# A change to a kernel

A Trainium2 kernel in raw Bass. Each change is traced through the code before it is run; then its result is given, and at the end why.

## The inputs

From the reference program:

~~~python
D_MODEL = 1024
BATCH = 1
SEQ = 256
DEPTH = 1
HEAD_DIM = 64
NSA_HEADS = D_MODEL // (2 * HEAD_DIM)
NSA_KV_GROUPS = max(1, NSA_HEADS // 4)
NSA_HPG = NSA_HEADS // NSA_KV_GROUPS
NSA_CMP_LEN = 32
NSA_CMP_STRIDE = 16
NSA_CMP_HID = 128
NSA_SEL_BLOCK = 64
NSA_SEL_TOP = 16
NSA_WINDOW = 512
NSA_Q_CHUNK = 64
MOBA_HEADS = D_MODEL // (2 * HEAD_DIM)
MOBA_BLOCK = 256
MOBA_TOP = 3
MOBA_Q_CHUNK = 32
N_EXPERTS = 32
TOP_K = 4
D_FF = 1024
SWIGLU_LIMIT = 7.0
SWIGLU_ALPHA = 1.702
MOE_BLOCK = 128
EPS = 1e-6
NEG = -1e30
FORCE_SCORE = 1e4
NSA_W = NSA_HEADS * HEAD_DIM
NSA_KV_W = NSA_KV_GROUPS * HEAD_DIM
MOBA_W = MOBA_HEADS * HEAD_DIM
MIX_W = NSA_W + MOBA_W
IN_WIDTHS = (NSA_W, NSA_KV_W, NSA_KV_W, NSA_KV_W, NSA_KV_W, NSA_KV_W, NSA_KV_W,
             3 * NSA_HEADS, MOBA_W, MOBA_W, MOBA_W)
IN_W = sum(IN_WIDTHS)
_gather_blocks = jax.vmap(jax.vmap(lambda blocks, idx: blocks[idx]))
DEPTH_2 = 2
N_META = 16
N_MIXERS = 2
SB_HEADS = 16
Q_BLOCK = 128
LRU_BLOCKS = 8
def setup_inputs(seed=0):
    out = dict(first_inputs(seed))
    for name, value in second_inputs(seed + 1).items():
        if name != "x":
            out[name + "_2"] = value
    return out
def setup_inputs(seed=0):
    import zlib
    import numpy as np
    out = dict(_drawn_inputs(seed))
    spreads = {}
    factors = {'ada_b': 2.932,
     'ln1_g': 8.0,
     'ln2_g': 4.435,
     'nsa_q_gain': 8.0,
     'nsa_k_gain': 8.0,
     'nsa_cmp_pos': 3.545,
     'moba_q_gain': 8.0,
     'moba_k_gain': 8.0,
     'router_b': 3.46,
     'exp_b1': 8.0,
     'exp_b2': 42.502,
     'norm_mix_2': 3.074,
     'lru_conv_b_2': 49.584,
     'lru_b_rg_2': 200.0,
     'lru_b_ig_2': 163.539,
     'norm_final_2': 23.533,
     'norm_mlp_2': 6.531}
    for name, (base, spread) in spreads.items():
        noise = np.random.default_rng([zlib.crc32(name.encode()), seed]).standard_normal(out[name].shape)
        drawn = base * np.exp(spread * noise) if base else spread * noise
        out[name] = jnp.asarray(drawn.astype(out[name].dtype))
    for name, factor in factors.items():
        out[name] = (out[name] * factor).astype(out[name].dtype)
    return out
~~~

## The kernel

This version passes the check below. Parts that the changes do not touch are left out, as marked.

~~~python
from contextlib import ExitStack
import numpy as np
import concourse.bass as bass
from concourse import mybir
F32 = mybir.dt.float32
BF16 = mybir.dt.bfloat16
I32 = mybir.dt.int32
ALU = mybir.AluOpType
ACT = mybir.ActivationFunctionType
AX = mybir.AxisListType
ds = bass.ds
P = 128
D = 1024
C = D // P
T = 256
META = 16
TT = META + T
DH = 64
EXPERTS = 32
CAP = 64
CHUNKS = T // CAP
TOP_K = 4
FF = 1024
EPS = 1e-6
FAR = 1e33
NEG = -1e30
LARGEST = 3e38
FLAT = 30.0
RING = 4
SLOT = 4096
ARENA = 32544
IN_CHUNKS = [(0, 512), (512, 512), (1024, 280), (1304, 512), (1816, 512), (2328, 512)]
IN_W = 2840
Z_KC, Z_VC, Z_KS, Z_VS, Z_KW, Z_VW, Z_G, Z_QM, Z_KM, Z_VM = 512, 640, 768, 896, 1024, 1152, 1280, 1304, 1816, 2328
HEAD_NORMS = {0: (0, 8, 0), 1: (Z_KS, 2, 8), 2: (Z_KW, 2, 10), 3: (Z_QM, 8, 12), 4: (Z_KM, 8, 20)}
HEAD_STATS = 28
A_LOADS = ([("mod", 0, 0), ("mod", 0, 1), ("in", 0, 0), ("mod", 0, 2), ("mod", 0, 3)]
           + [("in", 0, 1), ("in", 0, 2), ("ada", 1, 0), ("ada", 1, 1), ("in", 0, 3), ("ada", 1, 2), ("in", 0, 4),
              ("ada", 1, 3), ("in", 0, 5), ("cmp", 0, 0)] + [("ada", 2, k) for k in range(4)] + [("wout", 0, h) for h in range(2)])
A_CMP, A_N = A_LOADS.index(("cmp", 0, 0)), len(A_LOADS)
LATE_PARTS = (0, 1, 4, 7)
MOD_BANK, MOD_TURN_BANK = (6, 7, 7), (5, 7, 7)
B_LOADS = ([("qkv", 0, c) for c in range(6)] + [("wo", 0, c) for c in range(2)]
           + [("up", 0, c) for c in range(8)] + [("down", 0, c) for c in range(8)]
           + [("lin", 0, c) for c in range(3)] + [("gates", 0, 0), ("lin", 0, 3)] + [("lout", 0, c) for c in range(2)]
           + [("up", 1, c) for c in range(8)] + [("down", 1, c) for c in range(8)])
# ... lines 47 to 53 stand in the diff
PC_CONVB, PC_BRG, PC_BIG, PC_LAM, PC_NMIX, PC_NMLP, PC_NFIN, PC_GAIN, PC_POS = 128, 136, 144, 152, 160, 176, 192, 200, 204
PARAM_ROWS = (104, 108)
PARAMS = ([("ada_b", 8, 48), ("ln1_g", 56, 8), ("ln2_g", 64, 8), ("lru_conv_w_2", 72, 32)],
          [("lru_conv_b_2", 0, 8), ("lru_b_rg_2", 8, 8), ("lru_b_ig_2", 16, 8), ("lru_lambda_2", 24, 8),
           ("norm_mix_2", 32, 16), ("norm_mlp_2", 48, 16), ("norm_final_2", 64, 8),
           ("nsa_cmp_pos", 76, 32)])
GAINS = ("nsa_q_gain", "nsa_k_gain", "moba_q_gain", "moba_k_gain")
M_SH1, M_SC1, M_G1, M_SH2, M_SC2, M_G2 = 0, 8, 16, 24, 32, 40
N_QKV, N_WO, N_UP0, N_DOWN0, N_LIN, N_GIN, N_GATE, N_LOUT, N_UP1, N_DOWN1 = 0, 24, 32, 64, 72, 80, 81, 104, 112, 144
N_GIN1 = N_GATE + 16
UNITS = 12
SCATTER_ORDER = (0, 4, 1, 5, 2, 6, 3, 7)
FINAL_ORDER = (0, 4, 2, 6, 1, 5, 3, 7)
SCORES = 768
def slot_amounts(loads, first, amount):
    amount, out = list(amount), []
    for n, (kind, *_) in enumerate(loads):
        r = (first + n) % RING
        amount[r] += 16 * DMAS_OF.get(kind, 1)
        out.append((r, amount[r]))
    return out, amount
A_AT, A_AMOUNT = slot_amounts(A_LOADS, 0, [0] * RING)
B_AT, _ = slot_amounts(B_LOADS, A_N, [n + 16 * EXPERTS for n in A_AMOUNT])
def a_freed(n):
    kind, layer, c = A_LOADS[n]
    if (kind, c) == ("in", 0):
        return "in_first", 1
    if (kind, layer) == ("ada", 1):
        return "mod_added", c + 1
    return {"mod": ("mod_parts", c + 1), "ada": ("mod_parts", 4 * layer + c + 1), "in": ("z_done", 2 * (c + 1)),
            "cmp": ("cmp_hidden", 1), "wout": ("wout_done", 4 * (c + 1))}[kind]
def pass_freed(p, part):
    return ("w1_parts", p * 4 + (part + 1)) if part < 4 else ("w2_parts", p * 2 + (part - 3))
DOWN_PRODUCTS = ((("tokens", 0, 0), ("weights", 0, 0)), (("sum", 1), ("sum", 1)), (("sum", 2), ("sum", 2)),
                 (("sum", 0), ("sum", 0)), (("tokens", 0, 1), ("weights", 1, 0)), (("tokens", 1, 1), ("sum", 3)),
                 (("sum", 3), ("weights", 1, 1)))
FREED = (1, 2, 4, 8, 9, 10, 11)
def b_freed(n):
    kind, layer, c = B_LOADS[n]
    if kind == "down" and c % 4 < 3:
        return "down_parts", 6 * layer + 3 * (c // 4) + c % 4 + 1
    if kind == "down" and layer == 1:
        return "final_done", 7 * (c // 4 + 1)
    if kind == "down":
        return "chunk_done", N_DOWN0 + 4 * (c // 4 + 1)
    if kind == "gates":
        return "chunk_done", N_GATE + 16
    if kind == "lin" and c >= 2:
        return "chunk_done", N_GIN1 - 1 + 4 * (c - 1)
    first = {"qkv": N_QKV, "wo": N_WO, "lin": N_LIN, "lout": N_LOUT, "up": (N_UP0, N_UP1)[layer]}[kind]
    return "chunk_done", first + 4 * (c + 1)
def value_bank(n):
    return 6 + n % 2
def first_token(norm_number):
    return META if norm_number >= 3 else 0
def slope(head):
    return 2.0 ** -(head + 1)
class Chain:
    def __init__(self, eng, sem):
        self.eng, self.sem, self.n, self.base = eng, sem, 0, 0
    def link(self, ins):
        ins.then_inc(self.sem, 1)
        self.n += 1
        self.eng.wait_ge(self.sem, self.base + self.n)
class Area:
    def __init__(self, arena, at=0):
        self.arena, self.at = arena, at
    def take(self, *shape, dt=F32):
        size = int(np.prod(shape))
        words = size if dt in (F32, I32) else (size + 1) // 2
        part = self.arena[:, self.at:self.at + words]
        self.at += words
        assert self.at <= ARENA, self.at
        if dt != F32:
            part = part.bitcast(dt)
        names = "abcd"[:len(shape)]
        if len(shape) > 1:
            part = part.rearrange(f"p ({' '.join(names)}) -> p {' '.join(names)}",
                                  **{n: s for n, s in zip(names[1:], shape[1:])})
        return part
class Memory:
    def __init__(self, nc, ctx):
# ... lines 136 to 138 left out
        self.xT = sb("xT", [P, C, TT])
        self.hn = sb("hn", [P, C, TT])
        self.sq = sb("sq", [P, C, TT])
        self.rstd = sb("rstd", [P, TT])
        self.root = sb("root", [P, TT])
        self.prm = sb("prm", [P, 256])
        self.modT = sb("modT", [P, 48])
        self.ident = sb("ident", [P, P])
        self.ones = sb("ones", [P, P])
        self.eps = sb("eps", [P, 1])
        self.affine = sb("affine", [P, C])
        self.rw = sb("rw", [P, C, EXPERTS])
        self.rb = sb("rb", [1, EXPERTS])
        self.passes = sb("passes", [1, 1], I32)
        self.table = sb("table", [1, 2, 64], I32)
        self.lasts = sb("lasts", [1, EXPERTS], I32)
        self.ps = ctx.enter_context(nc.psum_tensor("ps", [P, 8, 512], F32))
        arena = sb("arena", [P, ARENA])
        a = Area(arena)
        self.x_tok = a.take(2, D)
        self.meta_tok = a.take(D)
        early_end = a.at
        self.params = a.take(2, P)
        self.cond = a.take(C)
        self.sig = a.take(C)
        self.condR = a.take(C, 32)
        self.modrow = a.take(512)
        self.gain8 = a.take(4)
        self.dist = a.take(384)
        self.cdist = a.take(2, 16)
        self.cmask = a.take(8, 2, 16)
        self.cbias = a.take(8, 2, 16)
        self.bias = a.take(4, SCORES)
        self.qT = a.take(2, 4, T)
        self.kA = a.take(2, T)
        self.kM = a.take(4, T)
        self.vcz = a.take(2, DH)
        self.cpz = a.take(8, P)
        self.probs0 = a.take(SCORES)
        self.PT = a.take(2, 2, 512)
        z_at = a.at
        self.z = a.take(2, IN_W)
        self.zsq = a.take(2, 512)
        self.ss = a.take(2, HEAD_STATS)
        self.hroot = a.take(2, HEAD_STATS)
        self.hrstd = a.take(2, HEAD_STATS)
        self.gates = a.take(2, 24)
        self.twice = a.take(2, 4, P)
        self.hid = a.take(P)
        self.hid2 = a.take(P)
        self.hidT = a.take(P)
        self.cw2 = a.take(2, DH)
        self.kcn = a.take(2, DH)
        self.kcz = a.take(2, 16)
        self.cstat = a.take(8)
        self.cs = a.take(16, 16)
        self.ce = a.take(16, 16)
        self.cmx = a.take(4, 16)
        self.fac = a.take(3, 8)
        self.sums = a.take(3, 4)
        self.nmax = a.take(3, 4)
        self.OT = a.take(C, T)
        early_all = a.at
        self.modacc = self.OT.rearrange("p c t -> p (c t)")
        a = Area(arena, ARENA - 864)
        self.eye4 = a.take(EXPERTS)
        self.sh_in = a.take(EXPERTS)
        self.sh_logit = a.take(EXPERTS)
        self.part = a.take(T)
        self.sh_row = a.take(512)
        self.diag = self.zsq.rearrange("p t (a d) -> p (t a) d", a=4)
        self.rw_sh = self.twice.rearrange("p t g d -> p (t g d)")[:, 0:C * EXPERTS].rearrange("p (c e) -> p c e", c=C)
        self.blk = Area(arena).take(2, 16, CAP)
        a = Area(arena)
        self.scores = a.take(2, SCORES)
        self.probs12 = a.take(2, SCORES)
        assert a.at <= early_end
        def spare(tile):
            return tile[:].rearrange("p c t -> p (c t)")
        self.y, self.selz, self.sg, self.act = (spare(self.sq)[:, 512 * n:512 * n + 512] for n in range(4))
        self.sel = spare(self.sq)[:, 2048:2176].rearrange("p (t n) -> p t n", t=2)
        self.selz = self.selz.rearrange("p (t n) -> p t n", t=2)
# ... lines 221 to 232 stand in the diff
        self.repl = a.take(2, 8)
        self.pick = a.take(2, EXPERTS)
        self.ew = a.take(2, EXPERTS)
        self.nbig = a.take(2)
        self.gsum = a.take(2)
        self.upper = a.take(P)
        self.key = a.take(2, CHUNKS * EXPERTS)
        self.wt = a.take(2, CHUNKS * EXPERTS)
        self.plan = a.take(6, EXPERTS)
# ... lines 242 to 248 stand in the diff
        self.seen = a.take(1)
        bias_at = ARENA - 864 - 2 * D
        w2_at = bias_at - 2 * SLOT
        held_at = w2_at - sum(words for _, words in HELD)
        assert a.at <= held_at
        a = Area(arena, held_at)
        self.held = [a.take(words) for _, words in HELD]
        self.w2 = a.take(2, SLOT)
        assert early_all <= bias_at - 2 * FF
        self.b1 = Area(arena, bias_at - 2 * FF).take(2, FF)
        a = Area(arena, bias_at)
        self.b2 = a.take(D)
        self.b1parts = a.take(2, FF, dt=BF16)
        a = Area(arena)
        self.bq = a.take(C, TT)
        self.bk = a.take(C, TT)
        self.bv = a.take(C, TT)
        self.vtok = a.take(3, D)
        self.bO = a.take(C, TT)
        self.za = a.take(3, 2, 432)
        self.sp = a.take(2, 2, 432)
        self.w = a.take(2, 2, 432)
        self.lower = a.take(P)
        self.mones = a.take(P)
        self.bmask = a.take(432, dt=BF16)
        self.identb = a.take(P, dt=BF16)
        a = Area(arena)
        self.mlp = a.take(32, TT)
        relu_at = a.at
        self.relu = a.take(8, TT)
        self.out_tok = Area(arena, relu_at).take(2, D)
        self.asum = a.take(4, 16, P)
        self.wsum = a.take(2, 4, 4, 256)
        self.ytok = a.take(2, D)
        self.fgain = a.take(D)
        self.part1 = a.take(256)
        self.part2 = a.take(256)
        self.part3 = a.take(256)
        self.ysq = spare(self.sq)[:, 0:2 * D].rearrange("p (t n) -> p t n", t=2)
        self.yss = a.take(2, 3)
        self.ysum = a.take(2)
        assert a.at <= ARENA
        a = Area(arena)
        self.gx = a.take(C, TT)
        self.g3 = a.take(C, TT)
        self.rec = a.take(C, TT + 4)
        self.u = a.take(C, TT)
        self.r = a.take(C, TT)
        self.ig = a.take(C, TT)
        self.la = a.take(C, TT)
        self.am = a.take(C, TT)
        self.th = a.take(C, TT)
        self.hs = a.take(C, TT)
        self.lamc = a.take(4, C)
    def bank(self, b):
        return self.ps[:, b, :]
    def token_sum(self, c):
        return self.ps[:, 4 + c // 2, T * (c % 2):T * (c % 2) + T]
CMP_DVE = ("tanh_in", "gelu", "hidT", "kroot_in", "k_ready", "exp_in", "probs")
CMP_ACT = ("tanh", "kroot", "exp")
SEMAPHORES = """
c_loaded x_loaded p0_loaded p1_loaded router_loaded bias_loaded
ident_ready consts_ready pool_chain dve_chain act_chain dve_chain2
prm_turned prm_ready sig_ready cond_ready x_turned x_placed squared norm_summed root_ready
mod_parts mod_added mod_rows mod_turned mod_ready h_ready
z_done in_first z_copied doubled heads_ssq heads_root heads_normed gates_ready
turned turned_act turned_dve
cmp_hidden cmp_dve cmp_act cmp_hidT_done cmp_kv_done
cmp_kT_done cmp_kT cmp_scored
scored  maxed exped factored scaled flipped flipped_dve flipped_act o_parts o_copied
diag_ready sh_in_ready sh_made sh_read
wout_done x1_ready x1_squared x1_summed parts_done part_ready
logits_done top_ready gate_exp picked weights_ready ranks_done w_turned w_placed h2_turned h2_placed
pool_moe routed split_ready
sel_ready gathered he_ready he_turned hTe_ready selt_done selz_ready selw_ready planned plan_turned w1_parts u_read g_ready sg_ready
a_ready a_turned aT_ready w2_parts y_ready sums_done x2_ready
b_root b_rstd b_squared b_summed_up b_h_ready b_relu
chunk_done down_parts chunk_dve v_turned v_placed b_consts
b_scored b_clamped b_exp b_ln b_sp b_summed b_w b_o_done b_o_copied
mlp_ready
# ... lines 329 to 340 left out
def program_sync(nc, sp, m, s, a):
    def slot(n):
        return m.ring[:, n, :]
    def source(kind, layer, c):
# ... lines 345 to 369 left out
        else:
            name = {"qkv": "sb_w_qkv_2", "wo": "sb_w_o_2", "lin": "lru_w_in_2", "lout": "lru_w_out_2",
                    "up": "mlp_w_up_2"}[kind]
            if kind == "lin":
# ... lines 374 to 395 left out
    for n, load_of in enumerate(A_LOADS):
# ... lines 397 to 406 left out
        elif n == RING - 1:
# ... lines 408 to 413 left out
            sp.dma_start(m.rw[:], a["router_w"][0].rearrange("(k p) e -> p k e", p=P)).then_inc(s["router_loaded"], 16)
            sp.dma_start(m.rb[:], a["router_b"]).then_inc(s["router_loaded"], 16)
            sp.dma_start(m.cw2, a["nsa_cmp_w2"][0].rearrange("v p d -> p v d")).then_inc(s["router_loaded"], 16)
    def load_held(j):
        expert, words = HELD[j]
        src = a["exp_w1"][0, expert, 0:2 * P, :].rearrange("(p k) n -> p (k n)", p=P)
        sp.dma_start(m.held[j], src[:, 0:words]).then_inc(s.held_loaded, 16)
    def load_rest(j):
        expert, words = HELD[j]
# ... lines 423 to 436 left out
    for part in range(PASS_LOADS):
        if part == 2:
            sp.wait_ge(s["o_copied"], 8)
            for j in range(len(HELD)):
# ... lines 441 to 455 left out
    for j, (held, words) in enumerate(HELD):
# ... lines 457 to 471 left out
def program_gpsimd(nc, pool, m, s, a):
# ... lines 473 to 548 left out
    g.memset(m.wtile, 0.0).then_inc(s["pool_moe"], 1)
# ... lines 550 to 569 left out
    for j, (expert, words) in enumerate(HELD):
# ... lines 571 to 575 left out
        pool.wait_ge(s.held_loaded, 16 * len(HELD))
# ... lines 577 to 583 left out
    def sum_squares(number, chunks):
        lo = first_token(number)
        for c in range(1, chunks):
            pool.wait_ge(s["b_squared"], C * number + c + 1)
            add = g.tensor_tensor(m.sq[:, 0, lo:TT], m.sq[:, 0, lo:TT], m.sq[:, c, lo:TT], ALU.add)
# ... lines 589 to 619 left out
def program_tensor(nc, pe, m, s, a):
# ... lines 621 to 643 left out
    def sum_squares(signal, base, out, lo, per):
        for c in range(C):
            if c % per == 0:
                pe.wait_ge(s[signal], base + c // per + 1)
            last = mm(out, m.ones[:], m.sq[:, c, lo:TT], start=(c == 0), stop=(c == C - 1))
# ... lines 649 to 701 left out
    def project_half(v, wt, half, chunks):
        for k in chunks:
# ... lines 704 to 707 left out
            last = mm(bank(v), m.hn[:, kk, META + P * t:META + P * t + P], wt[:, k, at:at + 512],
# ... lines 709 to 726 left out
    def project(v, blocks):
# ... lines 728 to 730 left out
        for k in blocks:
            last = mm(bank(v % 4)[:, 0:w], m.hn[:, k, META + P * t:META + P * t + P], wt[:, k, :],
# ... lines 733 to 904 left out
    def turn_tokens(c):
        pe.wait_ge(s["h_ready"], C + c + 1)
        for t in range(2):
            last = turn(bank(4 + 2 * t + c // 4)[:, P * (c % 4):P * (c % 4) + P],
                        m.hn[:, c, META + P * t:META + P * t + P], ident)
# ... lines 910 to 925 left out
    def logit_parts(c):
        r = c % 4
        return mm(bank(0)[32 * r:32 * r + 32, 0:T], m.rw[:, c, :], m.hn[:, c, META:TT], start=(c < 4), stop=(c >= 4))
# ... lines 929 to 931 left out
    def token_sums(c, first):
        for t in range(2):
            last = mm(bank(1 + t)[:, 0:1], m.sq[:, c, META + P * t:META + P * t + P], m.ones[:, 0:1], start=first,
# ... lines 935 to 966 left out
    def turn_plan():
# ... lines 968 to 971 left out
        for t in range(2):
            last = turn(bank(4)[:, P * t:P * t + P], m.wtile[:, t, :], ident)
# ... lines 974 to 986 left out
    def turn_gathered():
        for j in range(4):
            last = turn(bank(1)[:, P * j:P * j + P], m.he[:, P * j:P * j + P], ident)
# ... lines 990 to 1006 left out
    def expert_pass(p, expert, first=False):
# ... lines 1008 to 1014 left out
        for kk in range(4):
# ... lines 1016 to 1018 left out
            for k in (2 * kk, 2 * kk + 1):
                lhs = m.hTe[:, k % 4, 64 * (k // 4):64 * (k // 4) + 64]
# ... lines 1021 to 1043 left out
        for t in range(2):
            last = turn(bank(0)[:, P * t:P * t + P], m.selw[:, t, :], ident)
        last.then_inc(s["selt_done"], 1)
        pe.wait_ge(s["aT_ready"], p + 1)
        for half in range(2):
            pe.wait_ge(s.w2_loaded[half], expert * 16 + 16)
            w = m.w2[:, half, :].rearrange("p (k n) -> p k n", n=D)
            for q in range(4):
                for h in range(2):
                    last = mm(bank(3)[64 * h:64 * h + 64, :], m.aT[:, q, 64 * half:64 * half + 64],
# ... lines 1054 to 1077 left out
    def norm_sum(number):
        lo = first_token(number)
        pe.wait_ge(s["b_summed_up"], number + 1)
        mm(bank(7)[:, lo:TT], m.ones[:], m.sq[:, 0, lo:TT], start=True, stop=True).then_inc(s["norm_summed"], 1)
# ... lines 1082 to 1090 left out
    for c in range(4):
        dense(N_QKV + 4 * c, B_QKV + c, m.hn, order=FINAL_ORDER, made=("b_h_ready", 0) if c == 0 else None,
              waits=projection_waits(0, c, "chunk_dve", 0, sum_before=3))
    def project_values(c):
        w = b_slot(B_QKV + c)
        for q in range(4):
            pe.wait_ge(s["chunk_dve"], 4 * c + q - 3)
            for k in range(C):
                last = mm(bank(4 + q)[:, 0:TT], w[:, k, P * q:P * q + P], m.hn[:, k, :], start=(k == 0), stop=(k == C - 1))
# ... lines 1100 to 1173 left out
    def mlp(layer, n_up, n_down, l_up, l_down, norm_number, relu_before):
        lo = first_token(norm_number)
        for c in range(8):
            dense(n_up + 4 * c, l_up + c, m.hn, lo=lo, made=("b_h_ready", C * norm_number) if c == 0 else None,
# ... lines 1178 to 1242 left out
    for c in range(2):
        dense(N_LIN + 4 * c, B_LIN + c, m.hn, made=("b_h_ready", 2 * C) if c == 0 else None,
              waits=projection_waits(2, c, "chunk_dve", 40))
    def gate_input(n):
# ... lines 1247 to 1252 left out
        for k in range(C):
            last = mm(bank(n)[:, META:TT], w[:, k, P * q:P * q + P], m.hn[:, k, META:TT], start=(k == 0), stop=(k == C - 1))
# ... lines 1255 to 1284 left out
def program_scalar(nc, act, m, s, a):
# ... lines 1286 to 1288 left out
        f(dst, src, ACT.Copy, scale=scale).then_inc(s[name], 1)
# ... lines 1290 to 1294 left out
    for b in range(4):
        act.wait_ge(s["x_placed"], b + 1)
        xs = m.xT[:, 2 * b:2 * b + 2, META:TT]
        f(m.sq[:, 2 * b:2 * b + 2, META:TT], xs, ACT.Square).then_inc(s["squared"], 1)
# ... lines 1299 to 1369 left out
    for c in range(C):
        act.wait_ge(s["x1_ready"], c + 1)
        f(m.sq[:, c, META:TT], m.xT[:, c, META:TT], ACT.Square).then_inc(s["x1_squared"], 1)
# ... lines 1373 to 1381 left out
    def expert_pass(p):
# ... lines 1383 to 1385 left out
        copy(m.aT, bank(2).rearrange("p (q n) -> p q n", q=4), "aT_ready")
# ... lines 1387 to 1396 left out
    def squares(number, signal, base):
        lo = first_token(number)
        for c in range(C):
            act.wait_ge(s[signal], base + c + 1)
            f(m.sq[:, c, lo:TT], m.xT[:, c, lo:TT], ACT.Square).then_inc(s["b_squared"], 1)
# ... lines 1402 to 1405 left out
    for n, c in enumerate(FINAL_ORDER):
        act.wait_ge(s["x2_ready"], n + 1)
        f(m.hn[:, c, :], m.xT[:, c, :], ACT.Copy,
# ... lines 1409 to 1520 left out
    for t in range(2):
        copy(m.out_tok[:, t, 512:D], m.out_tok[:, t, 512:D], "out_ready_act", scale=m.rstd[:, t:t + 1])
def program_vector(nc, dve, m, s, a):
# ... lines 1524 to 1548 left out
    def first_modulation(h):
# ... lines 1550 to 1561 left out
        for c in range(4 * h, 4 * h + 4):
            v.tensor_scalar(m.hn[:, c, META:TT], m.hn[:, c, META:TT], m.affine[:, c:c + 1],
                            m.modT[:, M_SH1 + c:M_SH1 + c + 1], ALU.mult, ALU.add).then_inc(s["h_ready"], 1)
    def normed(h):
        half = slice(4 * h, 4 * h + 4)
        link(v.tensor_tensor(m.hn[:, half, META:TT], m.xT[:, half, META:TT],
                             m.rstd[:, 0:T].unsqueeze(1).to_broadcast([P, 4, T]), ALU.mult))
    dve.wait_ge(s["x_placed"], 4)
    dve.wait_ge(s["root_ready"], 1)
    link(v.reciprocal(m.rstd[:, 0:T], m.root[:, 0:T]))
# ... lines 1572 to 1697 left out
    for u in range(UNITS + 2):
        if u == 5:
            dve.wait_ge(s["router_loaded"], 48)
            link(v.tensor_tensor(m.rw_sh, m.rw[:],
# ... lines 1702 to 1738 left out
    def add_squares(c):
        dve.wait_ge(s["x1_squared"], c + 1)
        return v.tensor_tensor(m.sq[:, 0, META:TT], m.sq[:, 0, META:TT], m.sq[:, c, META:TT], ALU.add)
    for n in range(C):
# ... lines 1743 to 1751 left out
        v.tensor_scalar(m.hn[:, n, META:TT], xs, m.affine[:, n:n + 1], None, ALU.mult).then_inc(s["h_ready"], 1)
# ... lines 1753 to 1755 left out
    link(v.reciprocal(m.rstd[:, 0:2], m.root[:, 0:2]))
    dve.wait_ge(s["pool_moe"], 3)
    dve.wait_ge(s["logits_done"], 1)
    for t in range(2):
        last = v.scalar_tensor_tensor(m.padded[:, t, 0:EXPERTS], bank(3)[:, EXPERTS * t:EXPERTS * t + EXPERTS],
                                      m.rstd[:, t:t + 1], m.sh_logit, ALU.mult, ALU.add)
# ... lines 1762 to 1776 left out
    def select(code):
        for t in range(2):
            v.tensor_scalar(m.sel[:, t, :], m.slots[:, 0:CAP], m.key[:, t, ds(code, 1)], m.rstd[:, t:t + 1],
# ... lines 1780 to 1782 left out
    def gathered(p):
        dve.wait_ge(s["gathered"], p + 1)
        v.tensor_tensor(m.he, bank(0), m.sh_row, ALU.add).then_inc(s["he_ready"], 1)
    def turned_gather():
        v.tensor_copy(m.hTe, bank(1).rearrange("p (j n) -> p j n", j=4)).then_inc(s["hTe_ready"], 1)
# ... lines 1788 to 1817 left out
    for t in range(2):
        last = v.tensor_scalar(m.wtile[:, t, 0:EXPERTS], m.ew[:, t, :], m.gsum[:, t:t + 1], None, ALU.mult)
    last.then_inc(s["weights_ready"], 1)
    dve.wait_ge(s["weights_ready"], 1)
    link(v.tensor_copy(m.wt.rearrange("p t (c e) -> p t c e", c=CHUNKS),
                       m.wtile[:, :, 0:EXPERTS].unsqueeze(2).to_broadcast([P, 2, CHUNKS, EXPERTS])))
# ... lines 1824 to 1831 left out
    def expert_pass(p, first=False):
# ... lines 1833 to 1836 left out
        v.tensor_scalar(m.selw[:, 0, :], m.slots, m.key[:, 0, ds(code, 1)], m.wt[:, 0, ds(code, 1)],
                        ALU.is_equal, ALU.mult)
        v.tensor_scalar(m.selw[:, 1, :], m.slots, m.key[:, 1, ds(code, 1)], m.wt[:, 1, ds(code, 1)],
# ... lines 1840 to 1842 left out
        v.tensor_scalar(m.lin, bank(3), 7.0, -7.0, ALU.min, ALU.max).then_inc(s["u_read"], 1)
        dve.wait_ge(s["u_read"], p + 1)
        v.scalar_tensor_tensor(m.act, m.lin, 1.0, m.g, ALU.add, ALU.mult).then_inc(s["dve_chain2"], 1)
# ... lines 1846 to 1861 left out
    def token_scale(number):
        dve.wait_ge(s["b_root"], number + 1)
        lo = first_token(number)
        v.reciprocal(m.rstd[:, lo:TT], m.root[:, lo:TT]).then_inc(s["b_rstd"], 1)
        dve.wait_ge(s["b_rstd"], number + 1)
    def residual(n0, done, gain, lo=0):
        for n in range(C):
# ... lines 1869 to 1871 left out
            v.tensor_scalar(m.hn[:, n, lo:TT], m.xT[:, n, lo:TT], col(gain + n), None,
                            ALU.mult).then_inc(s["b_h_ready"], 1)
    token_scale(0)
    def projected(n):
        dve.wait_ge(s["chunk_done"], n + 1)
        src = bank(n % 8 if n < 16 else 4 + n % 4)[:, 0:TT]
        if n < 8:
            last = v.scalar_tensor_tensor(m.bq[:, n, :], src, DH ** -0.5, m.rstd[:], ALU.mult, ALU.mult)
        elif n < 16:
            last = v.tensor_tensor(m.bk[:, n - 8, :], src, m.rstd[:], ALU.mult)
        else:
            last = v.tensor_tensor(m.bv[:, n - 16, :], src, m.rstd[:], ALU.mult)
# ... lines 1884 to 1929 left out
    def mlp(layer, number, n_up, n_down, done, gain):
        lo = first_token(number)
        token_scale(number)
        for n in range(32):
# ... lines 1934 to 1936 left out
            v.scalar_tensor_tensor(m.relu[:, n % 8, lo:TT], bank(n % 8)[:, lo:TT], 0.0, m.rstd[:, lo:TT], ALU.max,
# ... lines 1938 to 1948 left out
    def gate_input(n):
        dve.wait_ge(s["chunk_done"], (N_GIN if n == 0 else N_GIN1 - 1 + n) + 1)
        v.tensor_tensor(m.gx[:, n, META:TT], bank(n)[:, META:TT], m.rstd[:, META:TT], ALU.mult).then_inc(
            s["chunk_dve"], 1)
    for c in range(C):
        dve.wait_ge(s["chunk_done"], N_LIN + c + 1)
        v.tensor_tensor(m.rec[:, c, 3:3 + TT], bank(c)[:, 0:TT], m.rstd[:], ALU.mult).then_inc(s["chunk_dve"], 1)
# ... lines 1956 to 2058 left out
        def put(out, a, b, after, op=ALU.add):
# ... lines 2060 to 2084 left out
    for n in range(32):
        dve.wait_ge(s["chunk_done"], N_UP1 + n + 1)
        dve.wait_ge(s["mlp_ready"], 32 + n - 7)
        v.scalar_tensor_tensor(m.relu[:, n % 8, META:TT], bank(n % 8)[:, META:TT], 0.0, m.rstd[:, META:TT], ALU.max,
# ... lines 2089 to 2107 left out
    v.reciprocal(m.rstd[:, 0:2], m.root[:, 0:2]).then_inc(s["b_rstd"], 1)
    dve.wait_ge(s["b_rstd"], 5)
    dve.wait_ge(s["y_scaled"], 4)
    for t in range(2):
        v.tensor_scalar(m.out_tok[:, t, 0:512], m.out_tok[:, t, 0:512], m.rstd[:, t:t + 1], None,
# ... lines 2113 to 2161 left out
~~~

## The check

Each version is built for the chip and then run in the instruction-level simulator with its race detector on. The run must end, and the outputs must be finite and agree with the reference within bounds. A version can fail by a data race, a semaphore race, a deadlock, NaN or inf, wrong values, a read of memory that it has not written, or a refusal by the build. The simulator fills memory that was never written with NaN and refuses most reads of bytes that still belong to an earlier tile.

## Change 1, to the kernel above

~~~diff
--- before.py
+++ after.py
@@ -47,7 +47,7 @@
 B_QKV, B_WO, B_UP0, B_DOWN0, B_LIN, B_GATES, B_LIN3, B_LOUT, B_UP1, B_DOWN1 = 0, 6, 8, 16, 24, 27, 28, 29, 31, 39
 DMAS_OF = {"wout": 4, "gates": 2, "mod": 2}
 PASS_LOADS = 6
-HELD = ((18, 4096), (22, 4096), (26, 4096), (30, 4096))
+HELD = ((14, 1536), (18, 4096), (22, 4096), (26, 4096), (30, 4096))
 PIECE = 512
 MAX_PASSES = EXPERTS + T * TOP_K // CAP - 1
 PC_C, PC_ADAB, PC_LN1, PC_LN2, PC_CONVW = 0, 8, 56, 64, 72
@@ -221,12 +221,14 @@
         self.actq, self.g = (spare(self.hn)[:, 512 * n:512 * n + 512] for n in range(2))
         self.aT = spare(self.hn)[:, 1024:1536].rearrange("p (q n) -> p q n", q=4)
         self.lin = spare(self.hn)[:, 1536:2048]
+        self.act, self.y = self.lin, spare(self.hn)[:, 1024:1536]
+        self.he = spare(self.sq)[:, 0:512]
+        self.hTe = spare(self.sq)[:, 1536:2048].rearrange("p (j n) -> p j n", j=4)
+        self.selw = self.rw[:].rearrange("p c e -> p (c e)").rearrange("p (t n) -> p t n", t=2)
+        self.wtile = self.rstd[:, 16:272].rearrange("p (t n) -> p t n", t=2)
         self.wT = self.root[:, 16:272].rearrange("p (t n) -> p t n", t=2)
         a = Area(arena)
         self.h2 = a.take(2, D)
-        self.wtile = a.take(2, P)
-        self.he = a.take(512)
-        self.hTe = a.take(4, P)
         self.padded = a.take(2, 36)
         self.marked = a.take(2, 36)
         self.top8 = a.take(2, 8)
@@ -242,7 +244,6 @@
         self.column = a.take(2)
         self.rowno = a.take(1)
         self.slots = a.take(P)
-        self.selw = a.take(2, P)
         self.eye3 = a.take(EXPERTS, dt=BF16)
         self.hot = a.take(CAP, dt=BF16)
         self.index = a.take(EXPERTS)
~~~

### Trace

1. Diff, hunk by hunk.
 - `HELD` gains `(14, 1536)` at the front. It touches `m.held`, `held_at`, `load_held`, `load_rest`, `held_loaded`.
 - `act` becomes `lin` (`hn` words 1536:2048). `y` becomes `hn` 1024:1536, the words of `aT`. `he` goes to `sq` 0:512, `hTe` to `sq` 1536:2048, `selw` to `rw`, `wtile` to `rstd` 16:272.
 - `wtile`, `he`, `hTe`, `selw` leave the arena, so later MoE tiles move down.

2. Space. The old tiles up to `seen` end at word 4936. `held_at` was 29632 - 8192 - 16384 = 5056. Removed: 256 + 512 + 512 + 256 = 1536 words. New end 3400; new `held_at` 3520. The margin stays 120 words (480 bytes), and `assert a.at <= held_at` holds.

3. Shapes. `rw` is 8 x 32 = 256 words, so t=2 gives n=128. `rstd` has 272 columns, so 16:272 is 256. `sq` and `hn` have 2176 words. All remain fp32 SBUF, legal for PE, DVE and Pool as before.

4. `wtile` on `rstd`. Does it cover the live statistic? `link(v.reciprocal(m.rstd[:, 0:2], m.root[:, 0:2]))` and `m.rstd[:, t:t + 1]` use columns 0 and 1, below 16. Does the memset hit early readers of `rstd[:, 0:T]`? The old `wtile` lay at arena 2048:2304, inside `probs12` (1536:3072), so its memset already had to follow attention, later than `normed`. Its wait itself is left out. `token_scale(0)` rewrites `rstd` only after the MoE. The zeroed columns 32:128 come from the same `g.memset(m.wtile, 0.0)`.

5. `selw` on `rw`. Last printed PE read is `logit_parts`; DVE reads `m.rw[:]` for `rw_sh` at u == 5. DVE passes `dve.wait_ge(s["logits_done"], 1)` before any `expert_pass` write. Closed there.

6. `he` and `hTe` on `sq`. `token_sums` and `add_squares` use `sq` for x1, and the reciprocal of their root precedes routing; `he` is written after `dve.wait_ge(s["gathered"], p + 1)`. Neighbours: `selz` 512:1024, `sg` 1024:1536, `sel` 2048:2176 do not intersect 0:512 or 1536:2048. The old owners, `y` and `act`, both moved. Closed.

7. `act` on `lin`. `v.scalar_tensor_tensor(m.act, m.lin, 1.0, m.g, ...)` now writes its own input. Output and input coincide element for element, with no shift; the Trainium skill's overlap hazard is for partial overlap in the two-port single-source modes, while this op has two tensor inputs. `dve.wait_ge(s["u_read"], p + 1)` covers the earlier `lin` write. The next `lin` write reads bank 3 of pass p + 1, after that pass's w1 products on PE, behind the turn of pass p. No stale use appears.

8. `y` on `aT`. `y` of pass p drains bank 3 after both halves read `m.aT`; `w2_parts` counts two a pass, so PE is finished with `aT`. In reverse, can ACT write `aT` of p + 1 while PE still scatters `y` of p? `copy(m.aT, bank(2)...)` follows the turn of p + 1. The Trainium skill's TensorE page has matmuls start and complete in program order, so a scatter issued in pass p precedes that turn. The scatter's place is left out.

9. End of MoE. ACT writes `hn[:, c, :]` by `FINAL_ORDER` after `x2_ready`. Chunk 4 covers words 1088:1360, or columns 64:336 of `y`, so scatters 0, 1, 2, 4, 5, 6 must be over. Whether `x2_ready` 2 covers them all turns on `sums_done`, whose lines are left out. The neighbouring chunks share banks (`4 + c // 2`), so draining needs at least bank-wise completion. A residual risk, with no fault shown.

10. `held[0]` at 3520:5056 now covers the tail of `condR`, `modrow`, `gain8`, `dist`, `cdist`, `cmask`, `cbias` and the first 12 words of `bias`. SP waits `o_copied` 8 first; the former held tiles already covered `bias`, `qT`, `PT`, `z`, so attention operands fit that wait. `condR`: the expert parts 0 and 1 reuse the slots of loads 17 and 18, whose freeing is `mod_parts` 11 and 12, the last `condR` reads. The final `modrow` turn is not printed.

11. Shifted tiles: `upper` goes from 3636 to 2356, into `probs12`, as `wtile` was. The Pool order around line 549 is left out; it is the same kind of wait `wtile` needed.

12. Partial hold. `src[:, 0:words]` takes 1536 of 2 x 2048 = 4096 words, three `PIECE`s. `held_loaded` reaches 80 and Pool waits `16 * len(HELD)` = 80. `load_rest` unpacks `words`, so a remainder is foreseen; its increments are left out.

13. Weighing: space matches exactly, and printed reads are ordered. The riskiest new access is `y` over `aT`, closed by the `a_turned`-before-`aT` chain with in-order PE. The remaining risk is a race through `modrow`, the Pool constants or the partial load. The forecast is a pass.

Verdict before the run: it passes the check (chance of passing: 68 in 100).

### Result

The version failed with a data race.

~~~text
RaceCondition: Single-core race (core 0)
WRITE(hn) without proper synchronization with prior op READ(hn) which is PE instruction #3073, but this WRITE is only synchronized with PE instructions through #3070.
Prior Instruction I-4420 :  PE Matmult wait:S[x2_ready]>=1 out=[dt.float32@ps_set+2304:[[4096, 128], [1, 256]]] in=[dt.float32@sq_set+512:[[2176, 64], [1, 256]], dt.float32@hn_set+1152:[[2176, 64], [1, 128]]] start_tensor_calc=False stop_tensor_calc=True tile_size=(64, 128) tile_position=(0, 0)  update:S[sums_done]++1
Current Instruction I-1590 : ACT Activation wait:S[x2_ready]>=2 out=[dt.float32@hn_set+1088:[[2176, 128], [1, 272]]] in=[dt.float32@xT_set+1088:[[2176, 128], [1, 272]], 0, dt.float32@prm_set+164:[[256, 128], [1, 1]], 0] func=ActivationFunctionType.Copy  update:S[b_h_ready]++1
~~~

## Trying a fix

Step 9 named this risk. PE I-4420 (#3073), scatter 1, reads `y` at `hn` word 1152; ACT I-1590 writes chunk 4 from 1088 on `x2_ready` 2, ordered only through #3070. The `hn` copies need all eight drains, hence every scatter.

~~~diff
--- before.py
+++ after.py
@@ -1406,5 +1406,5 @@
         f(m.root[:, lo:TT], bank(7)[:, lo:TT], ACT.Sqrt, bias=m.eps[:], scale=1.0 / D).then_inc(s["b_root"], 1)
     for n, c in enumerate(FINAL_ORDER):
-        act.wait_ge(s["x2_ready"], n + 1)
+        act.wait_ge(s["x2_ready"], C)
         f(m.hn[:, c, :], m.xT[:, c, :], ACT.Copy,
           scale=m.prm[:, PC_NMIX + c:PC_NMIX + c + 1]).then_inc(s["b_h_ready"], 1)
~~~

Each chunk of `xT` is drained only after its own scatter, so count 8 of `x2_ready` should order all reads of `y` before the copies into `hn`, chunks 5 and 3 included. The old loop already reached 8. A deadlock would need a drain that waits on an ACT copy, which is unlikely. No space changes. The larger risk is a second race, at the held tile, the Pool constants or the moved scratch. Chance of passing: 77 in 100.

The patched version passed the check.

The run confirms that the wait for all eight closes the reported race and brings no deadlock; it was not run on a chip. It cures the fault, but gives up the overlap of the `hn` copies with the drains. "The `hn` copies need all eight drains" is too wide: chunks 0, 1, 2, 6 and 7 miss `y`, and chunk 3 meets only words that scatters 0 and 4 read. That each drain follows its own scatter rests on left-out lines. The change stays whole.

## Why change 1 failed

The rule comes from the code's layout: a copy into `hn` has to follow every scatter that reads `y` in those words, not just its own chunk's. Before the change `y` lay in `sq` 0:512, out of reach of these copies, and the `hn` words held `aT`, whose PE reads end before `y` exists.

A chip could be harmed too: the Trainium skill's architecture page calls unsynchronised access by two engines to the same memory a real hazard. A late PE read would take residual data for `y`.

The trace in hindsight. Step 9 found the overlap and the scatters concerned (0, 1, 2, 4, 5, 6), then stopped at "draining needs at least bank-wise completion" and "no fault shown".

That assumption was false: in the report scatter 1, which writes bank 4, itself waits for `x2_ready` 1, the count on which ACT copies chunk 0 of the same bank. It would not have been enough either. `token_sum` uses bank `4 + c // 2`, so chunks 0 and 4 are in banks 4 and 6. Whole banks done at `x2_ready` 2 would cover 0, 1, 4 and 5, and leave 2 and 6 in banks 5 and 7. The second place of chunk 4 in `FINAL_ORDER`, with a wait that grows by one per chunk, pointed to the hazard, though the scatters' own lines are left out.

Step 13 called the `y` alias closed by the `aT` chain. That chain orders one pass against the next and says nothing of the writer of `hn` after the last pass. Step 13 also dropped the open risk of step 9 from its list. The risks it did list, `modrow`, the Pool constants and the partial load, brought no failure in the patched version. The space sums in step 2 recount correctly.

To carry over. When a scratch tile moves into a buffer that another engine refills chunk by chunk at the end of a phase, map each refill's words onto the tile and check that its wait count covers every last reader of those words, not just the readers of the same chunk.
